# A change to a kernel

A Trainium2 kernel in raw Bass for eight cores. Each change is traced through the code before it is run; then its result is given, and at the end why.

## The inputs

From the reference program:

~~~python
D_MODEL = 1024
BATCH = 16
SEQ = 2048
DEPTH = 2
N_MIXERS = 2
EPS = 1e-6
LRU_WIDTH = 1280
LRU_BLOCKS = 10
LRU_BLOCK_W = LRU_WIDTH // LRU_BLOCKS
LRU_CONV = 4
LRU_C = 8.0
N_HEADS = 16
HEAD_DIM = 64
N_KV = 4
GROUP = N_HEADS // N_KV
N_BRANCH = 3
CMP_BLOCK = 32
CMP_STRIDE = 16
CMP_HIDDEN = 256
SEL_BLOCK = 64
N_SELECT = 8
WINDOW = 512
Q_BLOCK = 64
FORCED_BONUS = 1e4
NEG = -1e30
Q_COLS = N_HEADS * HEAD_DIM
KV_COLS = 2 * N_KV * HEAD_DIM
NSA_IN = Q_COLS + N_BRANCH * KV_COLS + N_BRANCH * N_HEADS
D_FF = 3072
FFN_CONV = 3
def setup_inputs(seed: int = 0) -> dict:
    key = jax.random.key(seed)
    ks = iter(jax.random.split(key, 32))
    n_a = len(range(0, DEPTH, N_MIXERS))
    n_b = len(range(1, DEPTH, N_MIXERS))
    def nrm(shape, scale):
        return jax.random.normal(next(ks), shape, jnp.float32) * scale
    def gain(shape):
        return 1.0 + nrm(shape, 0.05)
    x = nrm((BATCH, SEQ, D_MODEL), 1.0)
    lru_norm_g = gain((n_a, D_MODEL))
    lru_w_in = nrm((n_a, D_MODEL, 2 * LRU_WIDTH), D_MODEL ** -0.5)
    lru_conv_w = nrm((n_a, LRU_CONV, LRU_WIDTH), LRU_CONV ** -0.5)
    lru_conv_b = nrm((n_a, LRU_WIDTH), 0.02)
    lru_gate_w = nrm((n_a, 2, LRU_BLOCKS, LRU_BLOCK_W, LRU_BLOCK_W), LRU_BLOCK_W ** -0.5)
    lru_gate_b = nrm((n_a, 2, LRU_WIDTH), 0.1)
    a_c = jax.random.uniform(next(ks), (n_a, LRU_WIDTH), jnp.float32, 0.9, 0.999)
    s = a_c ** (1.0 / LRU_C)
    lru_a_param = jnp.log(s) - jnp.log1p(-s)
    lru_w_out = nrm((n_a, LRU_WIDTH, D_MODEL), LRU_WIDTH ** -0.5)
    nsa_norm_g = gain((n_b, D_MODEL))
    nsa_w_in = nrm((n_b, D_MODEL, NSA_IN), D_MODEL ** -0.5)
    nsa_cmp_pos = nrm((n_b, 2, CMP_BLOCK, HEAD_DIM), 0.1)
    nsa_cmp_w1 = nrm((n_b, 2, CMP_BLOCK * HEAD_DIM, CMP_HIDDEN), (CMP_BLOCK * HEAD_DIM) ** -0.5)
    nsa_cmp_b1 = nrm((n_b, 2, CMP_HIDDEN), 0.02)
    nsa_cmp_w2 = nrm((n_b, 2, CMP_HIDDEN, HEAD_DIM), CMP_HIDDEN ** -0.5)
    nsa_w_out = nrm((n_b, Q_COLS, D_MODEL), Q_COLS ** -0.5)
    ffn_norm_g = gain((DEPTH, D_MODEL))
    ffn_w_in = nrm((DEPTH, D_MODEL, 2 * D_FF), D_MODEL ** -0.5)
    ffn_conv_w = nrm((DEPTH, FFN_CONV, D_FF), FFN_CONV ** -0.5)
    ffn_conv_b = nrm((DEPTH, D_FF), 0.02)
    ffn_w_out = nrm((DEPTH, D_FF, D_MODEL), D_FF ** -0.5)
    final_norm_g = gain((D_MODEL,))
    return {"x": x, "lru_norm_g": lru_norm_g, "lru_w_in": lru_w_in, "lru_conv_w": lru_conv_w,
            "lru_conv_b": lru_conv_b, "lru_gate_w": lru_gate_w, "lru_gate_b": lru_gate_b,
            "lru_a_param": lru_a_param, "lru_w_out": lru_w_out, "nsa_norm_g": nsa_norm_g,
            "nsa_w_in": nsa_w_in, "nsa_cmp_pos": nsa_cmp_pos, "nsa_cmp_w1": nsa_cmp_w1,
            "nsa_cmp_b1": nsa_cmp_b1, "nsa_cmp_w2": nsa_cmp_w2, "nsa_w_out": nsa_w_out,
            "ffn_norm_g": ffn_norm_g, "ffn_w_in": ffn_w_in, "ffn_conv_w": ffn_conv_w,
            "ffn_conv_b": ffn_conv_b, "ffn_w_out": ffn_w_out, "final_norm_g": final_norm_g}
~~~

## The kernel

This version passes the check below. Parts that the changes do not touch are left out, as marked.

~~~python
import contextlib
import numpy as np
import concourse.bass as bass
import concourse.mybir as mybir
from concourse.bass_utils import run_bass_kernel_spmd
F32 = mybir.dt.float32
BF16 = mybir.dt.bfloat16
AF = mybir.ActivationFunctionType
ALU = mybir.AluOpType
D = 1024
KC = 8
NT = 2048
TT = 512
NTT = 4
HT = 1024
LW = 1280
LN = 10
DFF = 3072
FJ = 24
EPS = 1e-6
SLOPES = [2.0 ** (-8.0 * (h + 1) / 16.0) for h in range(16)]
def tsl(tt):
    return slice(tt * TT, (tt + 1) * TT)
class Queue:
    def __init__(self, e):
        self.e = e
        self.met = {}
    def wait_ge(self, sem, v):
        if v > self.met.get(sem.name, 0):
            self.e.wait_ge(sem, v)
            self.met[sem.name] = v
class K:
    pass
def declare(K, nseq):
    nc = K.nc
    def din(name, shape, dt=F32):
        return nc.dram_tensor(name, list(shape), dt, kind="ExternalInput").ap()
    K.xT = din("xT", [nseq, 128, KC, NT])
    K.gains = din("gains", [128, 5, KC])
    K.lru_win = din("lru_win", [LN, 128, KC, 256])
    K.lru_gw = din("lru_gw", [LN, 128, 2, 128])
    K.lru_wout = din("lru_wout", [LN, 128, D])
    K.lru_vec = din("lru_vec", [128, LN, 8])
    K.ffn_win = din("ffn_win", [2, FJ, 128, KC, 256])
    K.ffn_wout = din("ffn_wout", [2, FJ, 128, D])
    K.ffn_vec = din("ffn_vec", [128, 2, FJ, 4])
    K.nsa_wch = din("nsa_wch", [24, 128, KC, 128])
    K.nsa_wtok = din("nsa_wtok", [128, KC, 560])
    K.nsa_w1 = din("nsa_w1", [2, 128, 16, 256])
    K.nsa_posP = din("nsa_posP", [128, 2, 16])
    K.nsa_b1T = din("nsa_b1T", [128, 4])
    K.nsa_w2k = din("nsa_w2k", [128, 2, 64])
    K.nsa_w2v = din("nsa_w2v", [128, 2, 64])
    K.c_qrow = din("c_qrow", [9, 16, NT])
    K.c_krow = din("c_krow", [64, NT])
    K.c_kcrow = din("c_kcrow", [9, 128])
    K.c_maskD = din("c_maskD", [128, 128])
    K.c_maskE = din("c_maskE", [128, 128])
    K.c_maskC = din("c_maskC", [128, NT])
    K.c_negI = din("c_negI", [128, 128])
    K.c_keep = din("c_keep", [128, 16, 32])
    K.c_addc = din("c_addc", [128, 16, 32])
    K.c_ident = din("c_ident", [128, 128])
    K.c_ovl = din("c_ovl", [128, 33])
    K.outT = nc.dram_tensor("outT", [nseq, 128, KC, NT], F32, kind="ExternalOutput").ap()
def allocate(K, top):
    nc = K.nc
    def on(stack):
        return lambda name, shape, dt=F32: stack.enter_context(nc.sbuf_tensor(name, list(shape), dt))
    sb = on(top)
    K.hT = sb("hT", [128, KC, NT])
    K.xn = sb("xn", [128, KC, NT], BF16)
    K.ones = sb("ones", [128, 128], BF16)
    K.gn = sb("gn", [128, 5, KC])
    K.lvec = sb("lvec", [128, LN, 8])
    K.lca = sb("lca", [128, LN, 2])
    K.fvec = sb("fvec", [128, 2, FJ, 4])
    K.lgb = sb("lgb", [128, LN, 2])
    K.epsc = sb("epsc", [128, 1])
    K.quarter = sb("quarter", [128, 1])
    K.carry = sb("carry", [128, 1])
    K.lc = [sb("lc%d" % i, [128, LN]) for i in range(6)]
    K.pair = [top.enter_context(nc.psum_tensor("pp%d" % i, [128, 2 * TT], F32))[:] for i in range(4)]
    K.psum = [K.pair[i // 2][:, (i % 2) * TT:(i % 2 + 1) * TT] for i in range(8)]
    K.xo = K.xn[:].rearrange("p k t -> p (k t)").bitcast(F32).rearrange("p (b k t) -> p b k t", b=2, k=KC)
    K.norm_buffers = {}
    def for_norms(flat, *stages):
        sq = [flat[:, i * 1024:(i + 1) * 1024].rearrange("p (k t) -> p k t", k=2) for i in range(2)]
        rs = [flat[:, (2 + i) * 1024:(3 + i) * 1024].bitcast(F32) for i in range(2)]
        for gi in stages:
            K.norm_buffers[gi] = sq, rs
    with contextlib.ExitStack() as ph:
        sb = on(ph)
        K.l_win = [sb("l_win%d" % i, [128, KC, 256], BF16) for i in range(2)]
        K.l_gw = [sb("l_gw%d" % i, [128, 2, 128], BF16) for i in range(2)]
        K.l_wo = [sb("l_wo%d" % i, [128, D], BF16) for i in range(5)]
        hy = sb("l_hy", [128, 8, NT], BF16)
        K.l_hy = [hy[:, i] for i in range(8)]
        for_norms(hy[:, 3:5].rearrange("p b t -> p (b t)"), 0, 1)
        K.l_y = [sb("l_y%d" % i, [128, HT]) for i in range(3)]
        K.l_xc = [sb("l_xc%d" % i, [128, HT]) for i in range(4)]
        K.l_xcb = [sb("l_xcb%d" % i, [128, HT], BF16) for i in range(2)]
        K.l_r = [sb("l_r%d" % i, [128, HT]) for i in range(2)]
        K.l_ig = [sb("l_ig%d" % i, [128, HT]) for i in range(2)]
        K.l_m = [sb("l_m%d" % i, [128, HT]) for i in range(2)]
    with contextlib.ExitStack() as ph:
        sb = on(ph)
        K.f_win = [sb("f_win%d" % i, [128, KC, 256], BF16) for i in range(2)]
        K.f_wo = [sb("f_wo%d" % i, [128, D], BF16) for i in range(8)]
        K.f_act = [sb("f_act%d" % i, [128, NT], BF16) for i in range(8)]
        K.f_apad = [sb("f_apad%d" % i, [128, 2 + NT]) for i in range(2)]
        K.f_ac = [sb("f_ac%d" % i, [128, HT]) for i in range(3)]
# ... lines 113 to 115 left out
        sb = on(ph)
        K.wch = [sb("n_wch%d" % i, [128, KC, 128], BF16) for i in range(3)]
        K.keep = sb("n_keep", [128, 16, 32], BF16)
        K.addc = sb("n_addc", [128, 16, 32], BF16)
        K.KA = sb("n_KA", [128, 2, 4, NT], BF16)
        for_norms(K.KA[:].rearrange("p a b c -> p (a b c)")[:, 10240:14336], 3)
        K.KCT = sb("n_KCT", [128, 4, 128], BF16)
        K.VCa = sb("n_VCa", [128, 4, 97], BF16)
        K.Vaug = sb("n_Vaug", [128, 2, 16, 4, 65], BF16)
        K.gts = sb("n_gts", [128, 16, 48])
        K.QA = sb("n_QA", [128, 3, 4, TT], BF16)
        K.ident = sb("n_ident", [128, 128], BF16)
        K.negI = sb("n_negI", [128, 128], BF16)
        K.maskD = sb("n_maskD", [128, 128], BF16)
        K.maskE = sb("n_maskE", [128, 128], BF16)
# ... lines 131 to 141 left out
        sb = on(ph)
        K.maskC = sb("n_maskC", [128, NT], BF16)
        K.pT = [sb("n_pT%d" % i, [128, 2 * TT], BF16) for i in range(3)]
        K.otok = [sb("n_otok%d" % i, [128, 4, 256]) for i in range(2)]
        K.otokb = [sb("n_otokb%d" % i, [128, 4, 256], BF16) for i in range(2)]
        K.otmp = [sb("n_otmp%d" % i, [128, 4, 64]) for i in range(2)]
        K.rden = [sb("n_rden%d" % i, [128, 4, 1]) for i in range(2)]
        K.ff = [sb("n_ff%d" % i, [128, 4, 1]) for i in range(2)]
        K.imp = sb("n_imp", [128, 4, 32])
        K.itmp = [sb("n_itmp%d" % i, [128, 4, 32]) for i in range(2)]
        K.top8 = sb("n_top", [128, 4, 8])
        K.selbp = sb("n_selbp", [128, 4, 128], BF16)
        sb("n_gap", [128, 24])
        K.wtok = sb("n_wtok", [128, KC, 560], BF16)
        K.oTq = K.wtok[:].rearrange("p k c -> p (k c)")[:, 0:KC * TT].rearrange("p (k t) -> p k t", t=TT)
def semaphores(K, stack):
    def sem(name):
        return stack.enter_context(K.nc.semaphore(name))
    def sems(name, n):
        return [sem("%s%d" % (name, i)) for i in range(n)]
    K.d_const = sem("d_const")
    K.d_x, K.d_out = sems("d_x", 4), sems("d_out", 4)
    K.d_lwin, K.d_lgw, K.d_lwo = sems("d_lwin", 2), sems("d_lgw", 2), sems("d_lwo", 5)
    K.d_fwin, K.d_fwo = sems("d_fwin", 2), sems("d_fwo", 8)
    K.d_wch, K.d_qrow = sems("d_wch", 3), sems("d_qrow", 3)
    K.d_nw1, K.d_nw2, K.d_nb1, K.d_krow = sem("d_nw_a"), sem("d_nw_b"), sem("d_nb"), sem("d_krow")
    K.d_wtok, K.d_ntab, K.d_nkeep = sem("d_wtok"), sem("d_ntab"), sem("d_nkeep")
    K.setup, K.lcstep, K.act_lc = sem("setup"), sem("lcstep"), sem("act_lc")
    K.sq_done, K.ss_done, K.ln_done, K.rs_done, K.xn_done = sem("sq_done"), sem("ss_done"), sem("ln_done"), sem("rs_done"), sem("xn_done")
    K.l_tile = sem("l_tile")
    K.l_tap, K.l_cast, K.l_gelu, K.l_tanh = sem("l_tap"), sem("l_cast"), sem("l_gelu"), sem("l_tanh")
    K.l_asq, K.l_a, K.l_mult = sem("l_asq"), sem("l_a"), sem("l_mult")
    K.l_carry, K.l_conv, K.l_ix, K.l_ixm = sem("l_carry"), sem("l_conv"), sem("l_ix"), sem("l_ixm")
    K.l_scan, K.l_hy_done, K.l_resid = sem("l_scan"), sem("l_hy_done"), sem("l_resid")
    K.f_tile, K.f_eva, K.f_tap, K.f_gelu = sem("f_tile"), sem("f_eva"), sem("f_tap"), sem("f_gelu")
    K.f_padz, K.f_conv, K.f_act_done, K.f_resid = sem("f_padz"), sem("f_conv"), sem("f_act_done"), sem("f_resid")
    K.n_p, K.p_act, K.p_dve, K.n_set = sem("n_p"), sem("p_act"), sem("p_dve"), sem("n_set")
    K.c_score, K.c_exp, K.c_pv, K.sum_free = sem("c_score"), sem("c_exp"), sem("c_pv"), sem("sum_free")
    K.n_fill, K.fill_act, K.fill_dve = sem("n_fill"), sem("fill_act"), sem("fill_dve")
    K.sel_done, K.o_done, K.v_step = sem("sel_done"), sem("o_done"), sem("v_step")
    K.selz, K.n_pzero = sem("selz"), sem("n_pzero")
def norm_tile(s, gi, tt):
    return (5 * s + gi) * NTT + tt
def after_norm(K, s, gi, tt=NTT - 1):
    return (norm_tile(s, gi, tt) + 1) * KC
def before_norm(K, s, gi, tt):
    if gi == 0:
        return K.d_x[tt], 16 * (s + 1)
    if gi == 1:
        return K.l_resid, 32 * s + 16 + 4 * (tt + 1)
    if gi == 3:
        return K.fill_dve, s * N_FD + FILL_OF["w", tt, 7].dves
    return K.f_resid, 96 * (2 * s + gi // 4) + 80 + 4 * (tt + 1)
def norm_bank(K, gi, tt):
    return K.psum[(4 if gi == 3 else 6) + tt % 2]
def norm_scalar(K, act, s, gi, tt):
    n = norm_tile(s, gi, tt)
    sq, rs = K.norm_buffers[gi]
    to = rs[tt % len(rs)]
    act.wait_ge(*before_norm(K, s, gi, tt))
    for i in range(4):
        act.wait_ge(K.ss_done, 4 * n + i - 1)
        act.e.activation(out=sq[i % 2], in_=K.hT[:, 2 * i:2 * i + 2, tsl(tt)], func=AF.Square).then_inc(K.sq_done, 1)
    act.wait_ge(K.ss_done, 4 * n + 4)
    act.wait_ge(K.xn_done, KC * (n - len(rs) + 1))
    act.wait_ge(K.setup, 3)
    act.e.activation(out=to, in_=norm_bank(K, gi, tt), func=AF.Ln, scale=1.0 / D, bias=K.epsc[:]).then_inc(K.ln_done, 1)
    act.wait_ge(K.ln_done, n + 1)
    act.e.activation(out=to, in_=to, func=AF.Exp, scale=-0.5).then_inc(K.rs_done, 1)
def norm_tensor(K, pe, s, gi, tt):
    n = norm_tile(s, gi, tt)
    ps = norm_bank(K, gi, tt)
    sq, rs = K.norm_buffers[gi]
    pe.wait_ge(K.setup, 3)
    pe.wait_ge(K.ln_done, n - 1)
    for i in range(4):
        pe.wait_ge(K.sq_done, 4 * n + i + 1)
        for j in range(2):
            mm = pe.e.matmul(ps[:], lhsT=K.ones[:], rhs=sq[i % 2][:, j, :], start=(i == 0 and j == 0), stop=(i == 3 and j == 1))
        mm.then_inc(K.ss_done, 1)
def norm_vector(K, dve, s, gi, tt):
    n = norm_tile(s, gi, tt)
    sq, rs = K.norm_buffers[gi]
    dve.wait_ge(K.d_const, 48)
    dve.wait_ge(*before_norm(K, s, gi, tt))
    if gi == 0 and s > 0:
        for t in range(NTT):
            dve.wait_ge(K.d_out[t], 16 * s)
    if gi == 4 and tt >= 2:
        dve.wait_ge(K.d_out[tt - 2], 16 * (s + 1))
    dve.wait_ge(K.rs_done, n + 1)
    for kc in range(KC):
        to = K.xo[:, tt % 2, kc, :] if gi == 4 else K.xn[:, kc, tsl(tt)]
        dve.e.scalar_tensor_tensor(out=to, in0=K.hT[:, kc, tsl(tt)], scalar=K.gn[:, gi, kc:kc + 1],
                                   in1=rs[tt % len(rs)], op0=ALU.mult, op1=ALU.mult).then_inc(K.xn_done, 1)
def consts_scalar(K, act):
    act.wait_ge(K.d_const, 48)
    act.e.activation(out=K.lc[0][:], in_=K.lvec[:, :, 7], func=AF.Abs).then_inc(K.act_lc, 1)
    act.wait_ge(K.act_lc, 1)
    act.e.activation(out=K.lc[1][:], in_=K.lc[0][:], func=AF.Exp, scale=-1.0).then_inc(K.act_lc, 1)
    act.wait_ge(K.act_lc, 2)
    act.e.activation(out=K.lc[2][:], in_=K.lc[1][:], func=AF.Ln, bias=1.0).then_inc(K.act_lc, 1)
def consts_vector(K, dve):
    e, t = dve.e, K.lc
# ... lines 246 to 249 left out
    dve.wait_ge(K.act_lc, 2)
    e.tensor_scalar(out=t[3][:], in0=t[1][:], scalar1=1.0 / 3.0, scalar2=-0.5, op0=ALU.mult, op1=ALU.add).then_inc(K.lcstep, 1)
    dve.wait_ge(K.lcstep, 1)
    e.tensor_tensor(out=t[3][:], in0=t[3][:], in1=t[1][:], op=ALU.mult).then_inc(K.lcstep, 1)
    dve.wait_ge(K.lcstep, 2)
    e.tensor_scalar(out=t[3][:], in0=t[3][:], scalar1=1.0, scalar2=None, op0=ALU.add).then_inc(K.lcstep, 1)
    dve.wait_ge(K.lcstep, 3)
    e.tensor_tensor(out=t[3][:], in0=t[3][:], in1=t[1][:], op=ALU.mult).then_inc(K.lcstep, 1)
    e.tensor_single_scalar(out=t[4][:], in_=t[1][:], scalar=0.03, op=ALU.is_lt).then_inc(K.lcstep, 1)
    dve.wait_ge(K.lcstep, 5)
    dve.wait_ge(K.act_lc, 3)
    e.tensor_tensor(out=t[3][:], in0=t[3][:], in1=t[2][:], op=ALU.subtract).then_inc(K.lcstep, 1)
    dve.wait_ge(K.lcstep, 6)
    e.tensor_tensor(out=t[3][:], in0=t[3][:], in1=t[4][:], op=ALU.mult).then_inc(K.lcstep, 1)
    dve.wait_ge(K.lcstep, 7)
    e.tensor_tensor(out=t[3][:], in0=t[3][:], in1=t[2][:], op=ALU.add).then_inc(K.lcstep, 1)
    e.tensor_scalar(out=t[5][:], in0=K.lvec[:, :, 7], scalar1=-1.0, scalar2=0.0, op0=ALU.mult, op1=ALU.max).then_inc(K.lcstep, 1)
    dve.wait_ge(K.lcstep, 9)
    e.tensor_tensor(out=t[3][:], in0=t[3][:], in1=t[5][:], op=ALU.add).then_inc(K.lcstep, 1)
    dve.wait_ge(K.lcstep, 10)
    e.tensor_scalar(out=K.lca[:, :, 0], in0=t[3][:], scalar1=-4.0, scalar2=None, op0=ALU.mult).then_inc(K.lcstep, 1)
    e.tensor_scalar(out=K.lca[:, :, 1], in0=t[3][:], scalar1=-8.0, scalar2=None, op0=ALU.mult).then_inc(K.lcstep, 1)
    e.tensor_scalar(out=K.lgb[:], in0=K.lvec[:, :, 5:7], scalar1=0.5, scalar2=None, op0=ALU.mult).then_inc(K.lcstep, 1)
def lru_order():
    order = []
    def tile(what, a, b, pair):
        order.append((what, a, b, pair))
    o = 0
    for n in range(LN + 1):
        if n == 0:
            for u in range(2):
                tile("x", 0, u, u)
                tile("y", 0, u, 2 + u)
            continue
        if n < LN:
            for u in range(2):
                tile("x", n, u, u)
        for u in range(2):
            tile("r", n - 1, u, 2)
            tile("i", n - 1, u, 3)
        if n < LN:
            for u in range(2):
                tile("y", n, u, 2 + u)
        if 6 <= n <= 8:
            for _ in range(6 if n < 8 else 4):
                tile("o", 0, o, o % 2)
                o += 1
    for i in range(16):
        tile("o", 1, i, i % 3)
    return order
LRU_TILES = lru_order()
LRU_N = len(LRU_TILES)
LRU_AT = {t[:3]: i for i, t in enumerate(LRU_TILES)}
def lru_conv(s, n, u):
    return 9 * (s * LN + n) + (3 if u == 0 else 9)
def lru_taken(K, s, tile):
    what, a, b = tile[:3]
    U = s * 2 * LN + 2 * a + b
    if what == "x":
        return K.l_conv, lru_conv(s, a, 1) - (1 if b == 0 else 0)
    if what == "y":
        return K.l_gelu, U + 1
    if what in ("r", "i"):
        return K.l_tanh, 2 * U + (1 if what == "r" else 2)
    return K.l_resid, 32 * s + 16 * a + b + 1
def lru_done(s, what, a, b):
    return LRU_N * s + LRU_AT[what, a, b] + 1
def usl(u):
    return slice(u * HT, (u + 1) * HT)
def lru_tensor(K, pe, s):
    e = pe.e
    last = {}
    for what, a, b, pair in LRU_TILES:
        if (what, a, b) == ("x", 0, 1):
            norm_tensor(K, pe, s, 0, 2)
            norm_tensor(K, pe, s, 0, 3)
        if what == "o" and (a, b) == (1, 8):
            pe.wait_ge(K.l_gelu, 2 * LN * (s + 1))
            norm_tensor(K, pe, s, 1, 0)
        if what == "o" and (a, b) == (1, 12):
            norm_tensor(K, pe, s, 1, 1)
        ps = K.pair[pair]
        if pair in last:
            pe.wait_ge(*lru_taken(K, s, last[pair]))
        else:
            if s > 0:
                pe.wait_ge(K.f_resid, 192 * s)
            if pair == 3:
                pe.wait_ge(K.ln_done, norm_tile(s, 0, 4))
        last[pair] = (what, a, b)
        if what in ("x", "y"):
            pe.wait_ge(K.d_lwin[a % 2], 16 * (5 * s + a // 2 + 1))
            col = 128 if what == "x" else 0
            for t in range(2):
                tt = 2 * b + t
                pe.wait_ge(K.xn_done, after_norm(K, s, 0, tt))
                for kc in range(KC):
                    mm = e.matmul(ps[:, tsl(t)], lhsT=K.l_win[a % 2][:, kc, col:col + 128], rhs=K.xn[:, kc, tsl(tt)], start=(kc == 0), stop=(kc == KC - 1))
        elif what in ("r", "i"):
            pe.wait_ge(K.d_lgw[a % 2], 16 * (5 * s + a // 2 + 1))
            pe.wait_ge(K.l_cast, s * 2 * LN + 2 * a + b + 1)
            for t in range(2):
                mm = e.matmul(ps[:, tsl(t)], lhsT=K.l_gw[a % 2][:, 0 if what == "r" else 1, :], rhs=K.l_xcb[b][:, tsl(t)], start=True, stop=True)
        else:
            tt, mp = b // 4, b % 4
            for j in range(5):
                pe.wait_ge(K.d_lwo[j], 16 * (2 * s + a + 1))
            pe.wait_ge(K.l_hy_done, s * 2 * LN + 2 * (5 * a + 4) + tt // 2 + 1)
            for h in range(2):
                m = 2 * mp + h
                for j in range(5):
                    mm = e.matmul(ps[:, tsl(h)], lhsT=K.l_wo[j][:, m * 128:(m + 1) * 128], rhs=K.l_hy[(5 * a + j) % 8][:, tsl(tt)], start=(j == 0), stop=(j == 4))
        mm.then_inc(K.l_tile, 1)
    norm_tensor(K, pe, s, 1, 2)
    norm_tensor(K, pe, s, 1, 3)
def lru_scalar(K, act, s):
    e = act.e
    for n in range(LN + 1):
        m = n - 1
        if n < LN:
            for u in range(2):
                if n == 0 and u == 1:
                    norm_scalar(K, act, s, 0, 2)
                    norm_scalar(K, act, s, 0, 3)
                U = s * 2 * LN + 2 * n + u
                act.wait_ge(K.l_tile, lru_done(s, "x", n, u))
                if n >= 2:
                    act.wait_ge(K.l_ix, U - 3)
                e.activation(out=K.l_xc[(2 * n + u) % 4][:], in_=K.pair[u], func=AF.Identity, scale=K.lvec[:, n, 3:4], bias=K.lvec[:, n, 4:5]).then_inc(K.l_tap, 1)
        if n >= 1:
            for u in range(2):
                U = s * 2 * LN + 2 * m + u
                for g, to in enumerate((K.l_r, K.l_ig)):
                    act.wait_ge(K.l_tile, lru_done(s, "r" if g == 0 else "i", m, u))
                    act.wait_ge(K.lcstep, 13)
                    if m >= 1:
                        act.wait_ge(K.l_hy_done, U - 1)
                    e.activation(out=to[u][:], in_=K.pair[2 + g], func=AF.Tanh, scale=0.5, bias=K.lgb[:, m, g:g + 1]).then_inc(K.l_tanh, 1)
            for u in range(2):
                U = s * 2 * LN + 2 * m + u
                act.wait_ge(K.l_tanh, 2 * U + 1)
                if m >= 1:
                    act.wait_ge(K.l_ixm, U - 1)
                e.activation(out=K.l_m[u][:], in_=K.l_r[u][:], func=AF.Exp, scale=K.lca[:, m, 1:2], bias=K.lca[:, m, 1:2]).then_inc(K.l_asq, 1)
                e.activation(out=K.l_r[u][:], in_=K.l_r[u][:], func=AF.Exp, scale=K.lca[:, m, 0:1], bias=K.lca[:, m, 0:1]).then_inc(K.l_a, 1)
            for u in range(2):
                U = s * 2 * LN + 2 * m + u
                act.wait_ge(K.l_asq, U + 1)
                e.activation(out=K.l_m[u][:], in_=K.l_m[u][:], func=AF.Sqrt, scale=-0.25, bias=K.quarter[:]).then_inc(K.l_mult, 1)
        if n < LN:
            for u in range(2):
                act.wait_ge(K.l_conv, lru_conv(s, n, u))
                if n >= 1:
                    act.wait_ge(K.l_tile, lru_done(s, "i", m, u))
                e.activation(out=K.l_xcb[u][:], in_=K.l_xc[(2 * n + u) % 4][:], func=AF.Identity).then_inc(K.l_cast, 1)
            for u in range(2):
                k = 2 * n + u
                act.wait_ge(K.l_tile, lru_done(s, "y", n, u))
                if k >= 3:
                    act.wait_ge(K.l_hy_done, s * 2 * LN + k - 2)
                e.activation(out=K.l_y[k % 3][:], in_=K.pair[2 + u], func=AF.Gelu_apprx_tanh).then_inc(K.l_gelu, 1)
    for tt in range(NTT):
        norm_scalar(K, act, s, 1, tt)
def lru_vector(K, dve, s):
    e = dve.e
    def conv(n, u):
        ps, xc = K.pair[u], K.l_xc[(2 * n + u) % 4]
        at = lru_conv(s, n, u) - (3 if u == 0 else 6)
        dve.wait_ge(K.l_tap, s * 2 * LN + 2 * n + u + 1)
        for back in (1, 2, 3):
            w = K.lvec[:, n, 3 - back:4 - back]
            if u == 1:
                dve.wait_ge(K.l_conv, at)
                e.scalar_tensor_tensor(out=xc[:, 0:back], in0=K.pair[0][:, HT - back:HT], scalar=w, in1=xc[:, 0:back], op0=ALU.mult, op1=ALU.add).then_inc(K.l_conv, 1)
                at += 1
            else:
                dve.wait_ge(K.l_conv, at)
            e.scalar_tensor_tensor(out=xc[:, back:HT], in0=ps[:, 0:HT - back], scalar=w, in1=xc[:, back:HT], op0=ALU.mult, op1=ALU.add).then_inc(K.l_conv, 1)
            at += 1
    def intake(m, u):
        U = s * 2 * LN + 2 * m + u
        dve.wait_ge(K.l_tanh, 2 * U + 2)
        dve.wait_ge(K.l_conv, lru_conv(s, m, u))
        e.scalar_tensor_tensor(out=K.l_ig[u][:], in0=K.l_ig[u][:], scalar=1.0, in1=K.l_xc[(2 * m + u) % 4][:], op0=ALU.add, op1=ALU.mult).then_inc(K.l_ix, 1)
    def resid(G, b):
        tt, mp = b // 4, b % 4
        i = LRU_AT["o", G, b]
        dve.wait_ge(K.l_tile, LRU_N * s + i + 1)
        if G == 1:
            dve.wait_ge(K.l_resid, 32 * s + b + 1)
        dst = K.hT[:, 2 * mp:2 * mp + 2, tsl(tt)]
        src = K.pair[LRU_TILES[i][3]].rearrange("p (m t) -> p m t", m=2)
        e.tensor_tensor(out=dst, in0=dst, in1=src, op=ALU.add).then_inc(K.l_resid, 1)
    def scan(m, u):
        U = s * 2 * LN + 2 * m + u
        r, ig = K.l_r[u], K.l_ig[u]
        dve.wait_ge(K.l_mult, U + 1)
        dve.wait_ge(K.l_ix, U + 1)
        e.tensor_tensor(out=ig[:], in0=ig[:], in1=K.l_m[u][:], op=ALU.mult).then_inc(K.l_ixm, 1)
        dve.wait_ge(K.l_a, U + 1)
        dve.wait_ge(K.l_ixm, U + 1)
        if u == 1:
            dve.wait_ge(K.l_carry, s * LN + m + 1)
        e.tensor_tensor_scan(out=r[:], data0=r[:], data1=ig[:], initial=(0.0 if u == 0 else K.carry[:]), op0=ALU.mult, op1=ALU.add).then_inc(K.l_scan, 1)
        dve.wait_ge(K.l_scan, U + 1)
        if u == 0:
            e.tensor_copy(out=K.carry[:], in_=r[:, HT - 1:HT]).then_inc(K.l_carry, 1)
        dve.wait_ge(K.l_gelu, U + 1)
        if m >= 8:
            dve.wait_ge(K.l_tile, lru_done(s, "o", 0, 15))
        e.tensor_tensor(out=K.l_hy[m % 8][:, usl(u)], in0=r[:], in1=K.l_y[(2 * m + u) % 3][:], op=ALU.mult).then_inc(K.l_hy_done, 1)
    o = 0
    for n in range(LN + 1):
        for u in range(2):
            if n == 0 and u == 1:
                norm_vector(K, dve, s, 0, 2)
                norm_vector(K, dve, s, 0, 3)
            if n < LN:
                conv(n, u)
            if n >= 1:
                intake(n - 1, u)
        if n >= 1:
            for u in range(2):
                if 6 <= n <= 8:
                    for _ in range(3 if n < 8 else 2):
                        resid(0, o)
                        o += 1
                scan(n - 1, u)
    for b in range(8):
        resid(1, b)
    norm_vector(K, dve, s, 1, 0)
    for b in range(8, 12):
        resid(1, b)
    norm_vector(K, dve, s, 1, 1)
    for b in range(12, 16):
        resid(1, b)
    norm_vector(K, dve, s, 1, 2)
    norm_vector(K, dve, s, 1, 3)
def lru_gpsimd(K, pool, s):
    e = pool.e
    for n in range(LN):
        b = n % 2
        if n >= 2:
            pool.wait_ge(K.l_tile, lru_done(s, "y", n - 2, 1))
        elif s > 0:
            pool.wait_ge(K.f_tile, FFN_N * (2 * s - 1) + FFN_AT["b", FJ - 1, 1] + 1)
        e.dma_start(out=K.l_win[b][:], in_=K.lru_win[n]).then_inc(K.d_lwin[b], 16)
        if n >= 2:
            pool.wait_ge(K.l_tile, lru_done(s, "i", n - 2, 1))
        elif s > 0:
            pool.wait_ge(K.f_resid, 192 * s)
        e.dma_start(out=K.l_gw[b][:], in_=K.lru_gw[n]).then_inc(K.d_lgw[b], 16)
        if n < 5:
            e.dma_start(out=K.l_wo[n][:], in_=K.lru_wout[n]).then_inc(K.d_lwo[n], 16)
    pool.wait_ge(K.l_tile, lru_done(s, "o", 0, 15))
    for n in range(5):
        e.dma_start(out=K.l_wo[n][:], in_=K.lru_wout[5 + n]).then_inc(K.d_lwo[n], 16)
def ffn_order():
    order = []
    for j in range(FJ):
        for u in range(2):
            order += [("a", j, u), ("b", j, u)]
        if j % 4 == 3 and j >= 7:
            order += [("o", j // 4 - 1, i) for i in range(16)]
    out = [t + (i % 4,) for i, t in enumerate(order)]
    return out + [("o", 5, i, i % 3) for i in range(16)]
FFN_TILES = ffn_order()
FFN_N = len(FFN_TILES)
FFN_AT = {t[:3]: i for i, t in enumerate(FFN_TILES)}
def ffn_taken(K, Z, tile):
    what, a, b = tile[:3]
    if what == "a":
        return K.f_tap, 48 * Z + 2 * a + b + 1
    if what == "b":
        return K.f_act_done, 48 * Z + 2 * a + b + 1
    return K.f_resid, 96 * Z + 16 * a + b + 1
def ffn_done(Z, what, a, b):
    return FFN_N * Z + FFN_AT[what, a, b] + 1
def ffn_tensor(K, pe, s, L):
    e, Z = pe.e, 2 * s + L
    last = {}
    for what, a, b, pair in FFN_TILES:
# ... lines 532 to 536 left out
        ps = K.pair[pair]
        if pair in last:
            pe.wait_ge(*ffn_taken(K, Z, last[pair]))
        elif L == 0:
            pe.wait_ge(K.l_resid, 32 * (s + 1))
# ... lines 542 to 549 left out
        last[pair] = (what, a, b)
        if what in ("a", "b"):
# ... lines 552 to 571 left out
def ffn_scalar(K, act, s, L):
    e, Z = act.e, 2 * s + L
    def gelu(k):
        act.wait_ge(K.f_conv, 2 * (48 * Z + k) + 2)
        e.activation(out=K.f_ac[k % 3][:], in_=K.f_ac[k % 3][:], func=AF.Gelu_apprx_tanh).then_inc(K.f_gelu, 1)
    for k in range(2 * FJ):
        j, u = k // 2, k % 2
        ps = K.pair[FFN_TILES[FFN_AT["a", j, u]][3]]
        act.wait_ge(K.f_tile, ffn_done(Z, "a", j, u))
        if j >= 2:
            act.wait_ge(K.f_conv, 2 * (48 * Z + 2 * (j - 2) + 1) + 2)
        e.activation(out=K.f_apad[j % 2][:, 2 + u * HT:2 + (u + 1) * HT], in_=ps, func=AF.Identity).then_inc(K.f_eva, 1)
        if k >= 3:
            act.wait_ge(K.f_act_done, 48 * Z + k - 2)
        e.activation(out=K.f_ac[k % 3][:], in_=ps, func=AF.Identity, scale=K.fvec[:, L, j, 2:3], bias=K.fvec[:, L, j, 3:4]).then_inc(K.f_tap, 1)
        if k >= 1 and not (k % 8 == 0 and k >= 16):
            gelu(k - 1)
        if k % 8 == 7 and k >= 15:
            gelu(k)
    for tt in range(NTT):
        norm_scalar(K, act, s, 2 + 2 * L, tt)
def ffn_vector(K, dve, s, L):
    e, Z = dve.e, 2 * s + L
    def times(k):
        j, u = k // 2, k % 2
        ps = K.pair[FFN_TILES[FFN_AT["b", j, u]][3]]
        dve.wait_ge(K.f_gelu, 48 * Z + k + 1)
        dve.wait_ge(K.f_tile, ffn_done(Z, "b", j, u))
        if j >= 8:
            dve.wait_ge(K.f_tile, ffn_done(Z, "o", j // 4 - 2, 15))
        e.tensor_tensor(out=K.f_act[j % 8][:, usl(u)], in0=K.f_ac[k % 3][:], in1=ps, op=ALU.mult).then_inc(K.f_act_done, 1)
    def resid(G, b):
        tt, mp = b // 4, b % 4
        i = FFN_AT["o", G, b]
        dve.wait_ge(K.f_tile, FFN_N * Z + i + 1)
        if G >= 1:
            dve.wait_ge(K.f_resid, 96 * Z + 16 * (G - 1) + b + 1)
        dst = K.hT[:, 2 * mp:2 * mp + 2, tsl(tt)]
        src = K.pair[FFN_TILES[i][3]].rearrange("p (m t) -> p m t", m=2)
        e.tensor_tensor(out=dst, in0=dst, in1=src, op=ALU.add).then_inc(K.f_resid, 1)
    dve.wait_ge(*((K.l_resid, 32 * (s + 1)) if L == 0 else (K.fill_dve, N_FD * (s + 1))))
    for i in range(2):
        e.memset(K.f_apad[i][:, 0:2], 0.0).then_inc(K.f_padz, 1)
    for k in range(2 * FJ):
# ... lines 616 to 618 left out
        for i, c in enumerate((1, 0)):
            dve.wait_ge(K.f_conv, 2 * (48 * Z + k) + i)
            e.scalar_tensor_tensor(out=K.f_ac[k % 3][:], in0=K.f_apad[j % 2][:, c + u * HT:c + (u + 1) * HT], scalar=K.fvec[:, L, j, c:c + 1],
                                   in1=K.f_ac[k % 3][:], op0=ALU.mult, op1=ALU.add).then_inc(K.f_conv, 1)
        if k >= 1 and not (k % 8 == 0 and k >= 16):
            times(k - 1)
# ... lines 625 to 639 left out
def ffn_gpsimd(K, pool, s, L):
    Z = 2 * s + L
# ... lines 642 to 656 left out
P_TILES = [(kind, c, tt) for tt in range(NTT) for kind, c in (("kv", 0), ("kv", 1), ("kk", 0))] + [("kk", 1, tt) for tt in range(NTT)] + \
# ... lines 658 to 661 left out
P_AT = {t: i for i, t in enumerate(P_TILES)}
P_N = len(P_TILES)
def p_takes(tile):
    kind, a, b = tile
    if kind == "kv":
# ... lines 667 to 678 left out
P_ACT = [sum(p_takes(t)[0] for t in P_TILES[:i + 1]) for i in range(P_N)]
P_DVE = [sum(p_takes(t)[1] for t in P_TILES[:i + 1]) for i in range(P_N)]
def p_emptied(K, q, s, tile):
    i = P_AT[tile]
    q.wait_ge(K.p_act, s * P_ACT[-1] + P_ACT[i])
    q.wait_ge(K.p_dve, s * P_DVE[-1] + P_DVE[i])
WCH_HERE = [0, 1, 12, 13, 2, 3, 14, 15, 4, 5, 6, 7]
def last_of_chunk(u):
    c = WCH_HERE[u]
    return ("kv", c, 3) if c < 4 else ("kk", c - 12, 3) if c >= 12 else ("q", (u - 8) // 2, (u - 8) % 2)
def wch_landed(K, s, u):
    before = sum(1 for v in range(N_WCH) if v % 3 == u % 3) * s
    return K.d_wch[u % 3], 16 * (before + u // 3 + 1)
def nsa1_tensor(K, pe, s):
    e = pe.e
    def bank(tile):
        i = P_AT[tile]
        if i >= 8:
            p_emptied(K, pe, s, P_TILES[i - 8])
        else:
            pe.wait_ge(K.f_resid, 192 * s + 96)
            if i >= 6:
                pe.wait_ge(K.ln_done, norm_tile(s, 2, 4))
        return K.psum[i % 8]
# ... lines 703 to 761 left out
def kv_halves(K, ps, a, tt, h):
    g = 2 * (a % 2) + h
    src = ps[h * 64:h * 64 + 64].rearrange("p (c f o) -> p o f c", f=8, o=2)
    return [(K.KVs[o * 64:o * 64 + 64, g, :, 32 * tt:32 * tt + 32], src[:, o]) for o in range(2)]
def nsa1_scalar(K, act, s):
    e = act.e
    for i, (kind, a, b) in enumerate(P_TILES):
        ps = K.psum[i % 8]
        if p_takes((kind, a, b))[0]:
            act.wait_ge(K.n_p, P_N * s + i + 1)
        if kind == "kv":
            if a >= 2:
                act.wait_ge(K.n_p, P_N * s + P_AT["hid", 0, 1] + 1)
            for out, src in kv_halves(K, ps, a, b, 0):
                e.activation(out=out, in_=src, func=AF.Identity).then_inc(K.p_act, 1)
        elif kind == "kk":
            e.activation(out=K.KA[0:64, a // 2, 2 * (a % 2), tsl(b)], in_=ps[0:64], func=AF.Identity).then_inc(K.p_act, 1)
        elif kind == "hid":
            act.wait_ge(K.p_dve, s * P_DVE[-1] + P_DVE[P_AT["cv", 0, 0]])
            if a == 1:
                act.wait_ge(K.n_p, P_N * s + P_AT["hid", 1, 1] + 1)
            e.activation(out=K.ghb[a][:, b, :], in_=ps[:, 0:508], func=AF.Gelu_apprx_tanh, bias=K.cbias[:, 2 * a + b:2 * a + b + 1]).then_inc(K.p_act, 1)
        elif kind == "v" and a % 2 == 0:
            e.activation(out=K.Vaug[:, :, a, :, 0:64], in_=ps[:].rearrange("p (b g d) -> p b g d", b=2, g=4), func=AF.Identity).then_inc(K.p_act, 1)
        elif kind == "w2" and a == 1:
            act.wait_ge(K.n_set, 7 * (s + 1))
            e.activation(out=K.VCa[0:127, :, 0:64], in_=ps[0:127, 0:256].rearrange("p (g d) -> p g d", d=64), func=AF.Identity).then_inc(K.p_act, 1)
        elif kind == "q":
            out, src = queries_out(K, a, b, ps)[0]
            e.activation(out=out, in_=src, func=AF.Identity, scale=0.125).then_inc(K.p_act, 1)
        elif kind == "gt":
            e.activation(out=K.gts[:, 8 * a:8 * a + 8, :], in_=ps[:, 0:384].rearrange("p (t c) -> p t c", c=48), func=AF.Sigmoid).then_inc(K.p_act, 1)
def nsa1_vector(K, dve, s):
    e = dve.e
# ... lines 796 to 799 left out
    for i, (kind, a, b) in enumerate(P_TILES):
        ps = K.psum[i % 8]
# ... lines 802 to 808 left out
        elif kind == "kk":
            e.tensor_copy(out=K.KA[0:64, a // 2, 2 * (a % 2) + 1, tsl(b)], in_=ps[64:128]).then_inc(K.p_dve, 1)
        elif kind == "cv":
            dve.wait_ge(K.n_set, 7 * s + 3)
# ... lines 813 to 825 left out
def query_rows(K, pool, s, k):
    qt, g = STEPS[k]
    pool.e.dma_start(out=K.QA[64:73, k % 3], in_=K.c_qrow[:, 4 * g:4 * g + 4, tsl(qt)]).then_inc(K.d_qrow[k % 3], 16)
# ... lines 829 to 864 left out
def nsa1_sync(K, sp, s):
    sp.wait_ge(K.xn_done, after_norm(K, s, 2))
    sp.e.dma_start(out=K.ovl[:], in_=K.c_ovl).then_inc(K.d_nb1, 16)
    sp.e.dma_start(out=K.b1T[:], in_=K.nsa_b1T).then_inc(K.d_nb1, 16)
STEPS = [(qt, g) for qt in range(NTT) for g in range(4)]
class Piece:
    def __init__(self, kind, r, kt, s0, s1, mask=None):
        self.kind, self.r, self.kt, self.s0, self.s1, self.mask = kind, r, kt, s0, s1, mask
        self.width = 128 * (s1 - s0 + 1)
def head_banks(qt, r):
    def sel(d):
        return Piece("s", r, 4 * qt + d, d, 3, "D")
    def win(d):
        return Piece("w", r, 4 * qt + d, d, 3, "D")
    def edge(d):
        return Piece("w", r, 4 * qt - 4 + d, 0, d, "E")
# ... lines 881 to 889 left out
def step_banks(qt):
    out = []
    for r in (0, 2):
        first, half0 = head_banks(qt, r)
        half1, second = head_banks(qt, r + 1)
        out += first + ([half0 + half1] if qt else []) + second
    return out
class Chunk:
    def __init__(self, k, banks):
        self.k, self.pieces = k, []
        for b, bank in enumerate(banks):
            off = b * TT
            for p in bank:
                p.off = off
                off += p.width
                self.pieces.append(p)
def attention_chunks():
    out = []
    def cmp_chunks(k):
        for r in (0, 2):
            out.append(Chunk(k, [[Piece("c", r, 0, 0, 3, "C")], [Piece("c", r + 1, 0, 0, 3, "C")]]))
# ... lines 911 to 918 left out
CHUNKS = attention_chunks()
N_CH = len(CHUNKS)
# ... lines 921 to 933 left out
SUM_OF, N_SUM = open_sums()
for _c, _ch in enumerate(CHUNKS):
    _ch.n = _c
LAST_OF = {}
CMP_LAST = {}
# ... lines 939 to 944 left out
    def __init__(self, kind, a, b, on_act):
        self.kind, self.a, self.b, self.on_act = kind, a, b, on_act
        self.n = 4 if kind in ("ot", "selt") else 8
def plan():
    fills, order = [], []
    def whole(f):
        fills.append(f)
        order.append(("fill", f, 0, f.n))
# ... lines 953 to 996 left out
PLAN, FILLS = plan()
N_FILL = len(FILLS)
def number_fills():
    a = d = 0
    u = len(WCH_HERE)
    for i, f in enumerate(FILLS):
        ops = 2 if f.kind == "q" else 1
        a, d = (a + ops, d) if f.on_act else (a, d + ops)
        f.i, f.acts, f.dves = i, a, d
        if f.kind in ("q", "w"):
            f.u = u
            u += 1
    return a, d, u
N_FA, N_FD, N_WCH = number_fills()
RING = {f.u: f for f in FILLS if f.kind in ("q", "w")}
FILL_OF = {(f.kind, f.a, f.b): f for f in FILLS}
def fill_emptied(K, q, s, f):
    q.wait_ge(K.fill_act, s * N_FA + f.acts)
    q.wait_ge(K.fill_dve, s * N_FD + f.dves)
# ... lines 1016 to 1099 left out
def queries_out(K, k, j, ps):
    return [(K.QA[0:64, k % 3, 2 * j + h, :], ps[h * 64:h * 64 + 64]) for h in range(2)]
# ... lines 1102 to 1126 left out
    for tt in range(NTT):
# ... lines 1128 to 1132 left out
    def then(ins):
        ins.then_inc(K.v_step, 1)
        steps[0] += 1
        return steps[0]
    def buffers_free(p):
        if p.sum >= 2:
            sem, n = ended[p.sum - 2]
            dve.wait_ge(sem, n)
            dve.wait_ge(K.sum_free, s * N_SUM + p.sum - 1)
# ... lines 1142 to 1236 left out
N_STEP = 16 * (4 * 4 + 3) + 16 * 4 * (2 * 2 + 1) + 16 * 6
# ... lines 1238 to 1251 left out
def tensor_program(K, nseq):
    pe = Queue(K.nc.tensor)
    for s in range(nseq):
        for tt in range(2):
            norm_tensor(K, pe, s, 0, tt)
        lru_tensor(K, pe, s)
        ffn_tensor(K, pe, s, 0)
        nsa1_tensor(K, pe, s)
        nsa2_tensor(K, pe, s)
        ffn_tensor(K, pe, s, 1)
def scalar_program(K, nseq):
    act = Queue(K.nc.scalar)
    consts_scalar(K, act)
    for s in range(nseq):
        for tt in range(2):
            norm_scalar(K, act, s, 0, tt)
        lru_scalar(K, act, s)
        ffn_scalar(K, act, s, 0)
        nsa1_scalar(K, act, s)
        nsa2_scalar(K, act, s)
        ffn_scalar(K, act, s, 1)
def vector_program(K, nseq):
    dve = Queue(K.nc.vector)
    consts_vector(K, dve)
    for s in range(nseq):
        for tt in range(2):
            norm_vector(K, dve, s, 0, tt)
        lru_vector(K, dve, s)
        ffn_vector(K, dve, s, 0)
        nsa1_vector(K, dve, s)
        nsa2_vector(K, dve, s)
        ffn_vector(K, dve, s, 1)
def gpsimd_program(K, nseq):
    pool = Queue(K.nc.gpsimd)
    for s in range(nseq):
        lru_gpsimd(K, pool, s)
        ffn_gpsimd(K, pool, s, 0)
        nsa1_gpsimd(K, pool, s)
        nsa2_gpsimd(K, pool, s)
        ffn_gpsimd(K, pool, s, 1)
# ... lines 1292 to 1297 left out
        for tt in range(NTT):
# ... lines 1299 to 1303 left out
    for tt in range(NTT):
        sp.wait_ge(K.xn_done, after_norm(K, nseq - 1, 4, tt))
        sp.e.dma_start(out=K.outT[nseq - 1, :, :, tsl(tt)], in_=K.xo[:, tt % 2]).then_inc(K.d_out[tt], 16)
    for tt in range(NTT):
        sp.wait_ge(K.d_out[tt], 16 * nseq)
def build(nseq=2):
    K.nc = nc = bass.Bass("TRN2", target_bir_lowering=False)
    declare(K, nseq)
    with contextlib.ExitStack() as st:
        semaphores(K, st)
        allocate(K, st)
        sync_program(K, nseq)
        gpsimd_program(K, nseq)
        tensor_program(K, nseq)
        scalar_program(K, nseq)
        vector_program(K, nseq)
    return nc
# ... lines 1321 to 1339 left out
def nsa_host(inp):
    f = np.ascontiguousarray
    w = {}
    W = inp["nsa_w_in"][0]
    Wr = W.reshape(KC, 128, 2608)
    def chunk(cols):
        return Wr[:, :, cols].transpose(1, 0, 2)
# ... lines 1347 to 1370 left out
def bf16_parts(v):
    parts = []
    rest = np.asarray(v, np.float64)
    for _ in range(3):
        bits = rest.astype(np.float32).view(np.uint32)
        bits = (bits + 0x7FFF + ((bits >> 16) & 1)) & np.uint32(0xFFFF0000)
        parts.append(bits.astype(np.uint32).view(np.float32))
        rest = rest - parts[-1].astype(np.float64)
    return parts
def const_tables():
    c = {}
    HUGE = -30000.0
# ... lines 1383 to 1419 left out
_CACHE = {}
# ... lines 1421 to 1434 left out
~~~

## The check

Each version is built for the chip and then run in the instruction-level simulator with its race detector on. The run must end, and the outputs must be finite and agree with the reference within bounds. A version can fail by a data race, a semaphore race, a deadlock, NaN or inf, wrong values, a read of memory that it has not written, or a refusal by the build. The simulator fills memory that was never written with NaN and refuses most reads of bytes that still belong to an earlier tile.

## Change 1, to the kernel above

~~~diff
--- before.py
+++ after.py
@@ -93,10 +93,10 @@
         sb = on(ph)
         K.l_win = [sb("l_win%d" % i, [128, KC, 256], BF16) for i in range(2)]
         K.l_gw = [sb("l_gw%d" % i, [128, 2, 128], BF16) for i in range(2)]
-        K.l_wo = [sb("l_wo%d" % i, [128, D], BF16) for i in range(5)]
+        K.l_wo = [sb("l_wo%d" % i, [128, D], BF16) for i in range(6)]
         hy = sb("l_hy", [128, 8, NT], BF16)
         K.l_hy = [hy[:, i] for i in range(8)]
-        for_norms(hy[:, 3:5].rearrange("p b t -> p (b t)"), 0, 1)
+        for_norms(hy[:, 2:4].rearrange("p b t -> p (b t)"), 0, 1)
         K.l_y = [sb("l_y%d" % i, [128, HT]) for i in range(3)]
         K.l_xc = [sb("l_xc%d" % i, [128, HT]) for i in range(4)]
         K.l_xcb = [sb("l_xcb%d" % i, [128, HT], BF16) for i in range(2)]
@@ -161,7 +161,7 @@
         return [sem("%s%d" % (name, i)) for i in range(n)]
     K.d_const = sem("d_const")
     K.d_x, K.d_out = sems("d_x", 4), sems("d_out", 4)
-    K.d_lwin, K.d_lgw, K.d_lwo = sems("d_lwin", 2), sems("d_lgw", 2), sems("d_lwo", 5)
+    K.d_lwin, K.d_lgw, K.d_lwo = sems("d_lwin", 2), sems("d_lgw", 2), sems("d_lwo", 6)
     K.d_fwin, K.d_fwo = sems("d_fwin", 2), sems("d_fwo", 8)
     K.d_wch, K.d_qrow = sems("d_wch", 3), sems("d_qrow", 3)
     K.d_nw1, K.d_nw2, K.d_nb1, K.d_krow = sem("d_nw_a"), sem("d_nw_b"), sem("d_nb"), sem("d_krow")
@@ -270,6 +270,9 @@
     e.tensor_scalar(out=K.lca[:, :, 0], in0=t[3][:], scalar1=-4.0, scalar2=None, op0=ALU.mult).then_inc(K.lcstep, 1)
     e.tensor_scalar(out=K.lca[:, :, 1], in0=t[3][:], scalar1=-8.0, scalar2=None, op0=ALU.mult).then_inc(K.lcstep, 1)
     e.tensor_scalar(out=K.lgb[:], in0=K.lvec[:, :, 5:7], scalar1=0.5, scalar2=None, op0=ALU.mult).then_inc(K.lcstep, 1)
+GROUP = [range(0, 4), range(4, 10)]
+O_TILES = {5: 3, 6: 3, 7: 3, 8: 3, 9: 4}
+BEGUN = 4
 def lru_order():
     order = []
     def tile(what, a, b, pair):
@@ -281,25 +284,35 @@
                 tile("x", 0, u, u)
                 tile("y", 0, u, 2 + u)
             continue
+        px = 0 if n == 1 else 2 * ((n - 1) % 2)
+        pg = 2 - px
         if n < LN:
             for u in range(2):
-                tile("x", n, u, u)
+                tile("x", n, u, px + u)
+        else:
+            for i in range(2):
+                tile("p", 1, i, px + i)
         for u in range(2):
-            tile("r", n - 1, u, 2)
-            tile("i", n - 1, u, 3)
+            tile("r", n - 1, u, pg)
+            tile("i", n - 1, u, pg + 1)
+        for _ in range(O_TILES.get(n, 0)):
+            tile("o", 0, o, pg + o % 2)
+            o += 1
         if n < LN:
             for u in range(2):
-                tile("y", n, u, 2 + u)
-        if 6 <= n <= 8:
-            for _ in range(6 if n < 8 else 4):
-                tile("o", 0, o, o % 2)
-                o += 1
-    for i in range(16):
-        tile("o", 1, i, i % 3)
+                tile("y", n, u, px + u)
+        else:
+            for i in range(2, BEGUN):
+                tile("p", 1, i, pg + i % 2)
+    for i in range(BEGUN):
+        tile("o", 1, i, px + i if i < 2 else pg + i % 2)
+    for i in range(BEGUN, 16):
+        tile("o", 1, i, (2, 0, 1)[i % 3])
     return order
 LRU_TILES = lru_order()
 LRU_N = len(LRU_TILES)
 LRU_AT = {t[:3]: i for i, t in enumerate(LRU_TILES)}
+LRU_PAIR = {t[:3]: t[3] for t in LRU_TILES}
 def lru_conv(s, n, u):
     return 9 * (s * LN + n) + (3 if u == 0 else 9)
 def lru_taken(K, s, tile):
@@ -314,6 +327,8 @@
     return K.l_resid, 32 * s + 16 * a + b + 1
 def lru_done(s, what, a, b):
     return LRU_N * s + LRU_AT[what, a, b] + 1
+def lru_wout_there(K, s, n):
+    return (K.d_lwo[n % 6], 16 * (2 * s + n // 6 + 1)) if n % 6 < 4 else (K.d_lwo[n % 6], 16 * (s + 1))
 def usl(u):
     return slice(u * HT, (u + 1) * HT)
 def lru_tensor(K, pe, s):
@@ -330,7 +345,8 @@
             norm_tensor(K, pe, s, 1, 1)
         ps = K.pair[pair]
         if pair in last:
-            pe.wait_ge(*lru_taken(K, s, last[pair]))
+            if last[pair][0] != "p":
+                pe.wait_ge(*lru_taken(K, s, last[pair]))
         else:
             if s > 0:
                 pe.wait_ge(K.f_resid, 192 * s)
@@ -352,13 +368,17 @@
                 mm = e.matmul(ps[:, tsl(t)], lhsT=K.l_gw[a % 2][:, 0 if what == "r" else 1, :], rhs=K.l_xcb[b][:, tsl(t)], start=True, stop=True)
         else:
             tt, mp = b // 4, b % 4
-            for j in range(5):
-                pe.wait_ge(K.d_lwo[j], 16 * (2 * s + a + 1))
-            pe.wait_ge(K.l_hy_done, s * 2 * LN + 2 * (5 * a + 4) + tt // 2 + 1)
+            blocks = list(GROUP[a])
+            begun = a == 1 and b < BEGUN
+            now = blocks[:-1] if what == "p" else blocks[-1:] if begun else blocks
+            for n in now:
+                pe.wait_ge(*lru_wout_there(K, s, n))
+            pe.wait_ge(K.l_hy_done, s * 2 * LN + 2 * now[-1] + tt // 2 + 1)
             for h in range(2):
                 m = 2 * mp + h
-                for j in range(5):
-                    mm = e.matmul(ps[:, tsl(h)], lhsT=K.l_wo[j][:, m * 128:(m + 1) * 128], rhs=K.l_hy[(5 * a + j) % 8][:, tsl(tt)], start=(j == 0), stop=(j == 4))
+                for n in now:
+                    mm = e.matmul(ps[:, tsl(h)], lhsT=K.l_wo[n % 6][:, m * 128:(m + 1) * 128], rhs=K.l_hy[n % 8][:, tsl(tt)],
+                                  start=(n == blocks[0]), stop=(n == blocks[-1]))
         mm.then_inc(K.l_tile, 1)
     norm_tensor(K, pe, s, 1, 2)
     norm_tensor(K, pe, s, 1, 3)
@@ -375,7 +395,7 @@
                 act.wait_ge(K.l_tile, lru_done(s, "x", n, u))
                 if n >= 2:
                     act.wait_ge(K.l_ix, U - 3)
-                e.activation(out=K.l_xc[(2 * n + u) % 4][:], in_=K.pair[u], func=AF.Identity, scale=K.lvec[:, n, 3:4], bias=K.lvec[:, n, 4:5]).then_inc(K.l_tap, 1)
+                e.activation(out=K.l_xc[(2 * n + u) % 4][:], in_=K.pair[LRU_PAIR["x", n, u]], func=AF.Identity, scale=K.lvec[:, n, 3:4], bias=K.lvec[:, n, 4:5]).then_inc(K.l_tap, 1)
         if n >= 1:
             for u in range(2):
                 U = s * 2 * LN + 2 * m + u
@@ -384,7 +404,7 @@
                     act.wait_ge(K.lcstep, 13)
                     if m >= 1:
                         act.wait_ge(K.l_hy_done, U - 1)
-                    e.activation(out=to[u][:], in_=K.pair[2 + g], func=AF.Tanh, scale=0.5, bias=K.lgb[:, m, g:g + 1]).then_inc(K.l_tanh, 1)
+                    e.activation(out=to[u][:], in_=K.pair[LRU_PAIR["r" if g == 0 else "i", m, u]], func=AF.Tanh, scale=0.5, bias=K.lgb[:, m, g:g + 1]).then_inc(K.l_tanh, 1)
             for u in range(2):
                 U = s * 2 * LN + 2 * m + u
                 act.wait_ge(K.l_tanh, 2 * U + 1)
@@ -407,20 +427,20 @@
                 act.wait_ge(K.l_tile, lru_done(s, "y", n, u))
                 if k >= 3:
                     act.wait_ge(K.l_hy_done, s * 2 * LN + k - 2)
-                e.activation(out=K.l_y[k % 3][:], in_=K.pair[2 + u], func=AF.Gelu_apprx_tanh).then_inc(K.l_gelu, 1)
+                e.activation(out=K.l_y[k % 3][:], in_=K.pair[LRU_PAIR["y", n, u]], func=AF.Gelu_apprx_tanh).then_inc(K.l_gelu, 1)
     for tt in range(NTT):
         norm_scalar(K, act, s, 1, tt)
 def lru_vector(K, dve, s):
     e = dve.e
     def conv(n, u):
-        ps, xc = K.pair[u], K.l_xc[(2 * n + u) % 4]
+        ps, xc = K.pair[LRU_PAIR["x", n, u]], K.l_xc[(2 * n + u) % 4]
         at = lru_conv(s, n, u) - (3 if u == 0 else 6)
         dve.wait_ge(K.l_tap, s * 2 * LN + 2 * n + u + 1)
         for back in (1, 2, 3):
             w = K.lvec[:, n, 3 - back:4 - back]
             if u == 1:
                 dve.wait_ge(K.l_conv, at)
-                e.scalar_tensor_tensor(out=xc[:, 0:back], in0=K.pair[0][:, HT - back:HT], scalar=w, in1=xc[:, 0:back], op0=ALU.mult, op1=ALU.add).then_inc(K.l_conv, 1)
+                e.scalar_tensor_tensor(out=xc[:, 0:back], in0=K.pair[LRU_PAIR["x", n, 0]][:, HT - back:HT], scalar=w, in1=xc[:, 0:back], op0=ALU.mult, op1=ALU.add).then_inc(K.l_conv, 1)
                 at += 1
             else:
                 dve.wait_ge(K.l_conv, at)
@@ -469,13 +489,15 @@
             if n >= 1:
                 intake(n - 1, u)
         if n >= 1:
-            for u in range(2):
-                if 6 <= n <= 8:
-                    for _ in range(3 if n < 8 else 2):
-                        resid(0, o)
-                        o += 1
-                scan(n - 1, u)
-    for b in range(8):
+            for _ in range(O_TILES.get(n, 0)):
+                resid(0, o)
+                o += 1
+            scan(n - 1, 0)
+            if n == LN:
+                for b in range(4):
+                    resid(1, b)
+            scan(n - 1, 1)
+    for b in range(4, 8):
         resid(1, b)
     norm_vector(K, dve, s, 1, 0)
     for b in range(8, 12):
@@ -499,11 +521,11 @@
         elif s > 0:
             pool.wait_ge(K.f_resid, 192 * s)
         e.dma_start(out=K.l_gw[b][:], in_=K.lru_gw[n]).then_inc(K.d_lgw[b], 16)
-        if n < 5:
+        if n < 6:
             e.dma_start(out=K.l_wo[n][:], in_=K.lru_wout[n]).then_inc(K.d_lwo[n], 16)
     pool.wait_ge(K.l_tile, lru_done(s, "o", 0, 15))
-    for n in range(5):
-        e.dma_start(out=K.l_wo[n][:], in_=K.lru_wout[5 + n]).then_inc(K.d_lwo[n], 16)
+    for n in range(6, LN):
+        e.dma_start(out=K.l_wo[n % 6][:], in_=K.lru_wout[n]).then_inc(K.d_lwo[n % 6], 16)
 def ffn_order():
     order = []
     for j in range(FJ):
~~~

### Trace

1. Hunks in order.
 - `allocate`: `l_wo` goes from 5 to 6 buffers (+2048 bytes per partition). The norm scratch for stages 0 and 1 moves from `hy[:, 3:5]` to `hy[:, 2:4]`.
 - `semaphores`: `d_lwo` goes from 5 to 6.
 - Constants `GROUP`, `O_TILES`, `BEGUN`.
 - `lru_order`: PSUM pairs alternate by n, and "p" (partial) tiles are new. `LRU_PAIR` and `lru_wout_there` are new.
 - `lru_tensor`: the pair wait is skipped after a "p"; the output-tile body uses groups of 4 and 6 blocks.
 - `lru_scalar`, `lru_vector`: pairs come from `LRU_PAIR`; the resids move.
 - `lru_gpsimd`: 6 first loads, then 4 second loads.

2. Space. The LRU stack in bytes per partition: `l_win` 8192, `l_gw` 1024, `l_wo` 12288, hy 32768, `l_y` 12288, `l_xc` 16384, `l_xcb` 4096, r, ig and m 8192 each (24576). The sum is 111616. Permanent tensors: hT 65536, xn 32768, and the small ones 256+160+320+80+768+80+12+240 = 1916, or 2368 with each rounded up to 64. The total is 211836 to 212288. The Trainium skill's SBUF page gives about 208 KiB usable, 212992. It fits, by a few hundred bytes at the worse rounding. The allocator's rounding is not printed.

3. Tiles by hand.
 - n=0: x00 on pair 0, y00 on 2, x01 on 1, y01 on 3.
 - n=1: px=0, pg=2. x(1,u) on 0,1; r,i(0,u) on 2,3; y(1,u) on 0,1.
 - n=2: px=2, pg=0. x on 2,3; r,i(1) on 0,1; y on 2,3.
 - n=5: px=0, pg=2. o0, o1, o2 on 2,3,2.
 - n=9: px=0, pg=2. o12..o15 on 2,3,2,3; y(9,u) on 0,1.
 - n=10: px=2, pg=0. p0, p1 on 2,3; r,i(9) on 0,1; p2, p3 on 0,1.
 - Then o(1,0..3) on 2,3,0,1, and o(1,4..) on 0,1,2,0 and so on.
 - `O_TILES` sums to 3+3+3+3+4 = 16, so every group 0 tile is issued once.

4. Does y(n,0) overwrite x(n,0) too early, now that both sit on pair px? `lru_taken` for x gives `lru_conv(s, a, 1) - 1` for u=0. conv(n,1) increments six times: boundary, main, three times over. The last read of x(n,0) is the back=3 boundary, the fifth, which yields exactly that value. For x(n,1) the full count is required. The ACT tap precedes conv through `l_tap`. Covered.

5. The other reuses. x(n) on px follows r,i(n-2,1), waited by `l_tanh`, or an o tile, waited by `l_resid`. At n=6, pair 2 last held o2, so the wait is 32s+3. r,i(n-1) on pg follow y(n-1), by `l_gelu`. o0 at n=5 follows r(4,1) on pair 2. o2 follows o0, so `l_resid` 1. Each wait names the reader of the last tile on that pair.

6. Can PE and DVE block each other at n=5? PE order: x5, r4, i4, o0..o2, y5. DVE order: conv(5,0), intake(4,0), conv(5,1), intake(4,1), three resids, scan(4,0), scan(4,1). o0 needs `l_hy_done` 2·3+1 = 7, met by scans at DVE's n=4. o2 needs resid 0, which waits only for o0. y5 needs conv(5,1), which precedes the resids. For y(5,1), ACT's gelu has k=11 and waits 20s+9, which is scan(4,0); that scan needs only l_mult, l_a and l_gelu from earlier ACT work. There is no cycle.

7. The last trip. At n=9 DVE does resid 12..15, then scan(8,0). That scan waits for o(0,15), issued by PE after r,i(8). o14 on pair 2 needs resid 12. At n=10, p0 on pair 2 needs `l_resid` 15, and p1 on pair 3 needs 16. p needs `l_hy_done` 2·8+0+1 = 17, which is scan(8,0). r(9,0) on pair 0 needs gelu y(9,0), and i(9,0) on pair 1 needs gelu y(9,1), whose k=19 waits 17 too. p2 on pair 0 follows r(9,1) by `l_tanh`. o(1,0) needs 2·9+0+1 = 19, scan(9,0). DVE does resid(1,0..3) after scan(9,0) and before scan(9,1), and those four tiles need only the first half of block 9. o(1,4) needs resid(1,2), already placed. Tiles 8 to 15 need 20, after scan(9,1). It proceeds to the end.

8. Does the skipped wait `if last[pair][0] != "p"` let a foreign tile onto a partial sum? Pair 2: p0 then o(1,0). Pair 3: p1 then o(1,1). Pair 0: p2 then o(1,2). Pair 1: p3 then o(1,3). Each successor is its own completion. The Trainium skill's PSUM page says `first_mm` clears the whole bank's written bits, so any start in between would spoil the sum. r,i(9) use pairs 0,1 while p0, p1 hold pairs 2,3, and p2, p3 come after r,i(9). In p, `start` holds at block 4 only; in the completion, `now` is [9], so start is false and stop true. The two halves are in separate banks. The sum over 4..9 is whole.

9. Stage 1 norms use banks 6 and 7, pair 3, whose last tenant is now o(1,1), not y(9,1). The printed `l_gelu` wait no longer names its reader. Is anything else guarding it? `norm_tensor` waits `sq_done`, and the squares wait `l_resid` 32s+16+4, which includes resid(1,1). From i=4 the list (2,0,1) avoids pair 3. The guard holds by another path.

10. Weights. Blocks 0..5 go to slots 0..5; blocks 6..9 go to slots 0..3 after o(0,15), the last reader of blocks 0..3. `lru_wout_there`: slots 0..3 receive two loads per sequence, wanting 16(2s+1), then 16(2s+2). Slots 4, 5 receive one, wanting 16(s+1). For s=1 those are 48, 64 and 32, matching. The second increment on a semaphore is issued only after PE has met the first, so no wait mixes two loads. Slot 5 is loaded for s=1 on the queue behind the f_resid 192s wait.

11. hy slots. Group 0 reads 0..3; group 1 reads 4..7, 0, 1. Blocks 8 and 9 wait for o(0,15) by `if m >= 8`. Slots 2 and 3 are free for stage 1 norms, whose squares wait a count above 16 resids. Stage 0's scratch is overwritten by block 2 at n=3 and block 3 at n=4, after DVE itself consumed rs and PE consumed sq for xn. Block 4 in slot 4 stays untouched by the norms, whereas 3:5 would have hit it.

12. Overlay with the FFN. New scratch lies at offsets 29696 to 37888, inside `f_act[1]` to `f_act[3]`. Those are written after gelu, which follows `xn_done` of stage 1. For s=1, ACT reaches stage 0 after norm 4 tile 3, which waits for every `f_resid`, hence every matmul reading f_act. Slot 5 of `l_wo` and most of hy slot 0 lie under `f_wo`. The waits in `ffn_gpsimd` are left out, as are stage 2 and 4 scratch positions and `sync_program`. The old layout also had every `f_wo` buffer under bytes read by the last output tiles.

13. Weighing. No fault found. The riskiest new access is the completion matmul o(1,i) onto a partial left open across r,i(9); the pair sequence in step 8 and `start=(n == blocks[0])` close it. The residue is the unseen FFN load waits and the narrow SBUF margin. The forecast is a pass.

Verdict before the run: it passes the check (chance of passing: 86 in 100).

### Result

The version passed the check. It also gave the right result on a Trainium2 chip.

## Why change 1 passed

A near version produced NaN or inf:

~~~text
NonfiniteError: l_hy has 384 nan elements, 0.5859375%
~~~

From that version to this one:

~~~diff
--- before.py
+++ after.py
@@ -97,5 +97,5 @@
         hy = sb("l_hy", [128, 8, NT], BF16)
         K.l_hy = [hy[:, i] for i in range(8)]
-        for_norms(hy[:, 3:5].rearrange("p b t -> p (b t)"), 0, 1)
+        for_norms(hy[:, 2:4].rearrange("p b t -> p (b t)"), 0, 1)
         K.l_y = [sb("l_y%d" % i, [128, HT]) for i in range(3)]
         K.l_xc = [sb("l_xc%d" % i, [128, HT]) for i in range(4)]
~~~

The place most easily broken is the stage 1 norm scratch laid inside `l_hy` while output tiles still read it. Group 1 is now blocks 4 to 9, so its tiles read slots 4, 5, 6, 7, 0 and 1. `for_norms(hy[:, 2:4]...)` uses slots 2 and 3, whose last readers are group 0's tiles; the stage 1 squares wait for `l_resid` at `32 * s + 16 + 4 * (tt + 1)`, past all 16 of group 0's residual additions.

With `hy[:, 3:5]` the squares fill slot 3 and the fp32 `rs` buffers fill slot 4: `rs[1]` covers its columns 1024 to 2047. PE issues `norm_tensor(K, pe, s, 1, 1)` just before tile ("o", 1, 12), and no wait of tiles 12 to 15 keeps the `Ln` and `Exp` writes to `rs[1]` away. Those tiles read `K.l_hy[4]` at columns 1536 to 2047.

The message fits: 384 is 0.5859375% of 65536, one [128, 512] operand. The all-ones matmul makes `rs` equal on every partition, so likely three fp32 values have low halves that read as bf16 NaN, times 128 partitions. The message does not name slot or tile. The deciding rule comes from the code: scratch may share only bytes with no pending reader. In the kernel before the change, group 1 was blocks 5 to 9, so slot 4 was free by then.

The trace in hindsight. The forecast was right. Step 11 decided it: it lists group 1's slots and says "Block 4 in slot 4 stays untouched by the norms, whereas 3:5 would have hit it", which the near version's run bears out. It did not say which tiles would collide: 12 to 15 with `rs[1]`. Step 13 ranked the open partial sums as riskiest instead; step 8 closes those. One detail of step 9 is false: "no longer" implies that the `l_gelu` wait named the last reader of pair 3 before the change, but there ("i", 9, 0) and ("i", 9, 1) already followed ("y", 9, 1) on pair 3, and their reader is the Tanh; the step's conclusion stands on the `l_resid` wait. Step 12 rested on left-out lines of `ffn_gpsimd` and `sync_program`, and step 2 on an unprinted allocator rounding; the passing run settles both doubts for the simulator, and the right chip result supports them there.

To carry over. When a change moves a block from an early output group to a late one, list the buffer slots that the late group still reads and compare them with any scratch overlaid on the same tensor, down to the columns and the tiles that follow the scratch's first write.
